# A change to a kernel

A Trainium2 kernel in raw Bass. Each change is traced through the code before it is run; then its result is given, and at the end why.

## The inputs

From the reference program:

~~~python
D_MODEL = 1024
BATCH = 1
SEQ = 512
DEPTH = 2
DEC_BATCH = 1
DEC_SEQ = 64
PAST_LEN = 256
CHUNK = 64
Q_BLOCK = 128
N_EVEN = (DEPTH + 1) // 2
N_ODD = DEPTH // 2
DEEP_ALPHA = (2.0 * DEPTH) ** 0.25
DEEP_BETA = (8.0 * DEPTH) ** -0.25
EPS = 1e-6
D_FF = 2816
GDN_H = 4
GDN_DK = 128
GDN_DV = 128
GDN_CONV = 4
GDN_QKV = GDN_H * (2 * GDN_DK + GDN_DV)
MLA_H = 4
MLA_NOPE = 128
MLA_ROPE = 64
MLA_V = 128
MLA_Q_LORA = 256
MLA_KV_LORA = 128
MLA_SCALE = (MLA_NOPE + MLA_ROPE) ** -0.5
ROPE_THETA = 10000.0
OFF_Z = GDN_QKV
OFF_B = OFF_Z + GDN_H * GDN_DV
OFF_A = OFF_B + GDN_H
OFF_QA = OFF_A + GDN_H
OFF_KVA = OFF_QA + MLA_Q_LORA
IN_COLS = OFF_KVA + MLA_KV_LORA + MLA_ROPE
MIX_OUT = GDN_H * GDN_DV + MLA_H * MLA_V
S5_M = 16
S5_G = D_MODEL // S5_M
S5_P = 64
kernel_name = 'hybrid_streaming_gdn_mla_s5'
~~~

The reference program's inputs, by name, type and shape:

~~~text
x_prompt: float32 [1, 512, 1024]
x_sample: float32 [1, 64, 1024]
c_prompt: float32 [1, 1024]
c_sample: float32 [1, 1024]
cache_mla_latent: float32 [1, 1, 256, 128]
cache_mla_krope: float32 [1, 1, 256, 64]
state_gdn: float32 [1, 1, 4, 128, 128]
state_gdn_conv: float32 [1, 1, 3, 1536]
state_s5_re: float32 [1, 1, 64, 64]
state_s5_im: float32 [1, 1, 64, 64]
w_ada: float32 [2, 1024, 9216]
b_ada: float32 [2, 9216]
ln_g: float32 [2, 3, 1024]
ln_b: float32 [2, 3, 1024]
w_ff_in: float32 [2, 2, 1024, 5632]
w_ff_out: float32 [2, 2, 2816, 1024]
w_mix_in: float32 [1, 1024, 2504]
gdn_conv_w: float32 [1, 4, 1536]
gdn_a_log: float32 [1, 4]
gdn_dt_bias: float32 [1, 4]
gdn_norm_w: float32 [1, 128]
mla_q_norm: float32 [1, 256]
mla_w_q_b: float32 [1, 256, 768]
mla_kv_norm: float32 [1, 128]
mla_w_kv_b: float32 [1, 128, 1024]
w_mix_out: float32 [1, 1024, 1024]
s5_lambda_re: float32 [1, 64, 64]
s5_lambda_im: float32 [1, 64, 64]
s5_log_dt: float32 [1, 64]
s5_b_re: float32 [1, 64, 64, 16]
s5_b_im: float32 [1, 64, 64, 16]
s5_c_re: float32 [1, 64, 16, 64]
s5_c_im: float32 [1, 64, 16, 64]
s5_d: float32 [1, 1024]
s5_w_glu: float32 [1, 1024, 1024]
s5_w_out: float32 [1, 1024, 1024]
~~~

## The kernel

This version passes the check below. Parts that the changes do not touch are left out, as marked.

~~~python
from contextlib import ExitStack
import numpy as np
import concourse.bass as bass
from concourse import mybir
F32 = mybir.dt.float32
F32R = mybir.dt.float32r
ALU = mybir.AluOpType
ACT = mybir.ActivationFunctionType
AX = mybir.AxisListType
P = 128
D = 1024
KD = D // P
SEQ, DEC = 512, 64
TOKENS = SEQ + DEC
# ... lines 15 to 31 left out
HEADS = 4
SUB = 8
NC = TOKENS // SUB
# ... lines 35 to 41 left out
MLA_SCALE = float((128 + 64) ** -0.5)
# ... lines 43 to 49 left out
C_RNS = C_ALOG + 1
# ... lines 51 to 67 left out
class Chain:
    def __init__(self, eng, sem):
        self.eng, self.sem, self.n = eng, sem, 0
    def step(self, ins):
        self.n += 1
        ins.then_inc(self.sem, 1)
        self.eng.wait_ge(self.sem, self.n)
def trunk(nc, i, o):
# ... lines 76 to 137 left out
    ps = nc.alloc_psum_tensor("ps", [P, 8, 512], F32)
# ... lines 139 to 192 left out
    def split_hi(act, g):
# ... lines 194 to 196 left out
        act.activation(w_hi[:, g % NS, 0:WIDTH[g]], w_raw[:, g % NS, 0:WIDTH[g]], ACT.Copy).then_inc(s_whi, 1)
    def split_lo(dve, g):
# ... lines 199 to 202 left out
        dve.tensor_tensor(w_lo[:, g % NS, 0:WIDTH[g]], w_raw[:, g % NS, 0:WIDTH[g]],
                          w_hi[:, g % NS, 0:WIDTH[g]].bitcast(F32), ALU.subtract).then_inc(s_wlo, 1)
    def three(pe, out, wh, wl, mh, ml, start, stop):
        m = None
        for n_, (w, mv) in enumerate(((wh, mh), (wh, ml), (wl, mh))):
# ... lines 208 to 212 left out
        for n_, (w, mv) in enumerate(((wh, mh), (wh, ml), (wl, mh))):
# ... lines 214 to 217 left out
    def keep_warm(pe, bank_, count):
        w = w_hi[:, first["mla"] % NS, :]
        for _ in range(count):
            pe.matmul(ps[:, bank_, :], w[:, 0:P], w[:, P:P + 512], start=True, stop=True)
# ... lines 222 to 325 left out
    def ffn_vector(dve, f):
        site = (0, 2, 3, 5)[f]
        stages = s5_parameter_stages_vector(dve) if f == 2 else {}
        for s, (j0, n) in enumerate(SEGS):
            g0, h0 = first[f"in{f}{s}"], FT * f + j0
            for b in range(n):
# ... lines 332 to 338 left out
                dve.tensor_tensor(h_lo[:, b, :], hf[:, b % 2, :], h_hi[:, b, :].bitcast(F32),
                                  ALU.subtract).then_inc(s_hl, 1)
# ... lines 341 to 395 left out
    def ln_scalar(act, name, n):
        g_next = done(name)
        sq, ln_std, _ = ln_tiles(n)
        for a in range(2):
# ... lines 400 to 410 left out
            for k in range(KD):
                act.wait_ge(s_nrm, ln_count(n, a, k))
                act.activation(half(x, k, a), half(x, k, a), ACT.Identity, scale=ln_g[:, n, k:k + 1],
# ... lines 414 to 416 left out
    def u_scalar(act, n, a, between={}):
# ... lines 418 to 421 left out
        for k in range(KD):
# ... lines 423 to 426 left out
            act.activation(u_full(n)[:, k, lo:hi], x[:, k, lo:hi], ACT.Identity, scale=u_scale[:, n, k, 0:1],
                           bias=u_shift[:, n, k, 0:1]).then_inc(s_uf, 1)
            if n != 4:
                wait_modulated(act, n, a, k)
                act.activation(half(u_hi, k, a), half(u_f32, k, a), ACT.Copy).then_inc(s_uhi, 1)
# ... lines 432 to 441 left out
    def u_gpsimd(pool, n):
        for a in range(2):
            for k in range(KD):
                pool.wait_ge(s_uhi, ln_count(nth(n), a, k))
                pool.tensor_tensor(half(u_lo, k, a), half(u_f32, k, a), half(u_hi, k, a).bitcast(F32),
                                   ALU.subtract).then_inc(s_up, 1)
# ... lines 448 to 451 left out
    def ln_vector(dve, name, n):
# ... lines 453 to 461 left out
        for a in range(2):
# ... lines 463 to 467 left out
            for k in range(KD):
                dve.tensor_tensor(half(x, k, a), half(x, k, a), pair(1)[:, a, :], ALU.subtract).then_inc(s_cen, 1)
# ... lines 470 to 559 left out
    def scale_vector(dve, n):
        link = chains["dve"].step
        shift, scale = mod[:, 3 * n, :, :], mod[:, 3 * n + 1, :, :]
# ... lines 563 to 565 left out
        link(with_bias(dve, 3 * n + 1, scale))
        if n == 0:
            dve.tensor_scalar(u_scale[:, 0, :, :], scale, 1.0, None, ALU.add)
# ... lines 569 to 573 left out
        link(dve.tensor_scalar(scale, scale, 1.0, None, ALU.add))
        dve.tensor_tensor(u_scale[:, n, :, :], scale, g, ALU.mult)
        link(dve.tensor_tensor(u_shift[:, n, :, :], scale, b, ALU.mult))
# ... lines 577 to 589 left out
    kd = rd("kd", [P, 5 * HEADS, P])
# ... lines 591 to 605 left out
    ctok = ru2("ctok", [P, 5, P])
    ge = ru2("ge", [P, HEADS, 10])
    KP0 = ru2.at
    names = ("kp", "vp", "dl", "xi", "zi", "ys", "cm")
    BYTES = HEADS * P * 4
    places = (E1 + QT * TOKENS * 4, E1 + QT * TOKENS * 4 + BYTES, RM0, RM0 + BYTES, KV0, A0 + 20480, A0 + 20480 + BYTES)
    sets = [[ru2(n, [P, HEADS, P]) for n in names],
# ... lines 613 to 649 left out
    s_col = sem("frame_columns_ready")
    s_g1 = [sem(f"block_gram_ready_{w}") for w in range(2)]
    s_dx = [sem(f"block_exponents_ready_{w}") for w in range(2)]
    s_de = [sem(f"block_decays_ready_{w}") for w in range(2)]
    s_kv = [sem(f"block_scaled_ready_{w}") for w in range(2)]
    s_cm = [sem(f"level_part_ready_{w}") for w in range(2)]
# ... lines 656 to 658 left out
    s_xz = [sem(f"level_inverse_ready_{w}") for w in range(2)]
    s_uw = [sem(f"block_solution_ready_{w}") for w in range(2)]
# ... lines 661 to 691 left out
    def mix_in_scalar(act):
        def evacuate(r, m_, dst_p0, dst_p1, dst_s):
            src = pair(2 * r + m_)
            act.activation(dst_p0, src[:, 0:1, :], ACT.Copy)
            act.activation(dst_p1, src[:, 1:2, 0:SEQ - HALF], ACT.Copy)
            return act.activation(dst_s, src[:, 1:2, SEQ - HALF:HALF], ACT.Copy)
# ... lines 698 to 715 left out
        for b in range(4):
            split_hi(act, g_in + 8 + b)
            act.wait_ge(s_blk, g_in + 7 + b)
            for m_ in range(2):
                last = act.activation(halves(dest[2 * b + m_]), pair(2 * (b % 2) + m_), ACT.Copy)
            last.then_inc(s_evac, 1)
    def mix_in_vector(dve):
# ... lines 723 to 726 left out
        W = PADW - 3
        for b in range(6):
            split_lo(dve, g_in + b + 2)
            dve.wait_ge(s_evac, g_in + b + 1)
            for m_ in range(2):
# ... lines 732 to 734 left out
                for a in range(CONV):
                    wcol = cols[:, C_CONV + 4 * t + a:C_CONV + 4 * t + a + 1]
                    if a:
                        dve.wait_ge(s_conv, 4 * t + a)
                        ins = dve.scalar_tensor_tensor(out=ctmp[:, m_, 0:W], in0=xp[:, t, a:a + W],
                                                       scalar=wcol, in1=ctmp[:, m_, 0:W],
                                                       op0=ALU.mult, op1=ALU.add)
                    else:
                        ins = dve.tensor_scalar(ctmp[:, m_, 0:W], xp[:, t, 0:W], wcol, None, ALU.mult)
                    ins.then_inc(s_conv, 1)
# ... lines 745 to 749 left out
    def norms_scalar(act):
        act.wait_ge(s_qkv, QT)
        act.wait_ge(s_evac, g_in + 10)
        step = lambda ins, n_: (ins.then_inc(s_ga, 1), act.wait_ge(s_ga, n_))
        gates = (lambda: act.activation(rows[0:4, :], misc[64:68, :], ACT.Sigmoid),
                 lambda: act.activation(t1[0:4, :], misc[96:100, :], ACT.Identity, bias=cols[96:100, C_DT:C_DT + 1]),
                 lambda: act.activation(t2[0:4, :], t1[0:4, :], ACT.Abs),
                 lambda: act.activation(t2[0:4, :], t2[0:4, :], ACT.Exp, scale=-1.0),
                 lambda: act.activation(t2[0:4, :], t2[0:4, :], ACT.Ln, bias=1.0),
                 lambda: act.activation(cols[0:4, C_ALOG:C_ALOG + 1], cols[0:4, C_ALOG:C_ALOG + 1], ACT.Exp))
        act.wait_ge(s_gv, 1)
        for n_ in range(11):
# ... lines 762 to 767 left out
        step(act.activation(rows[32:36, :], gcum[0:4, :], ACT.Copy), 7)
        step(act.activation(t3[0:4, :], gcum[0:4, :], ACT.Exp), 8)
        step(act.activation(rows[96:100, :], t1[0:4, :], ACT.Exp), 9)
        act.wait_ge(s_nss, 11)
        act.activation(halves(rstd[0:10, :]), pair(0)[0:10], ACT.Sqrt, bias=cols[0:10, C_RNB:C_RNB + 1],
                       scale=cols[0:10, C_RNS:C_RNS + 1]).then_inc(s_nst, 1)
    def norms_vector(dve):
        dve.wait_ge(s_qkv, QT)
        dve.wait_ge(s_out, 32)
        dve.memset(ckv[:, KEYS:KPAD], 0.0)
        dve.memset(rm[0:4, :], 1.0)
        dve.memset(rows[:, :], 0.0).then_inc(s_gv, 1)
        dve.wait_ge(s_gv, 1)
        dve.memset(rm[0:4, :].rearrange("p (c t) -> p c t", t=CH)[:, :, 0:1], 0.0).then_inc(s_gv, 1)
        dve.wait_ge(s_ga, 6)
        dve.scalar_tensor_tensor(out=t1[0:4, :], in0=t1[0:4, :], scalar=0.0, in1=t2[0:4, :], op0=ALU.max,
                                 op1=ALU.add).then_inc(s_gv, 1)
        dve.wait_ge(s_gv, 3)
        dve.tensor_scalar(t1[0:4, :], t1[0:4, :], cols[0:4, C_ALOG:C_ALOG + 1], -1.0, ALU.mult,
                          ALU.mult).then_inc(s_dve, 1)
        chains["dve"].n += 1
        dve.wait_ge(s_dve, chains["dve"].n)
        dve.tensor_tensor_scan(gcum[0:4, :], rm[0:4, :], t1[0:4, :], 0.0, ALU.mult, ALU.add).then_inc(s_gv, 1)
        dve.wait_ge(s_gv, 4)
        g3 = gcum[0:4, :].rearrange("p (c t) -> p c t", t=CH)
        dve.tensor_tensor(t1[0:4, :].rearrange("p (c t) -> p c t", t=CH),
                          g3[:, :, CH - 1:CH].broadcast_to([4, 9, CH]), g3, ALU.subtract).then_inc(s_gv, 1)
        dve.wait_ge(s_ga, 9)
        dve.tensor_tensor(rows[64:68, :], rows[0:4, :], t3[0:4, :], ALU.mult).then_inc(s_gv, 1)
        dve.wait_ge(s_nst, 1)
        dve.reciprocal(rn[0:10, :], rstd[0:10, :]).then_inc(s_rn, 1)
        for j in range(10):
            dve.wait_ge(s_rb, j + 1)
            spread = pair(1 + j % 3)
            if j < 8:
                ins = dve.tensor_tensor(halves(qkv[:, j, :]), halves(qkv[:, j, :]), spread, ALU.mult)
            elif j == 8:
                for m_ in range(2):
                    ins = dve.scalar_tensor_tensor(out=halves(qa[:, m_, :]), in0=halves(qa[:, m_, :]),
                                                   scalar=cols[:, C_QN + m_:C_QN + m_ + 1], in1=spread,
                                                   op0=ALU.mult, op1=ALU.mult)
            else:
                ins = dve.scalar_tensor_tensor(out=halves(ckv[:, 0:TOKENS]), in0=halves(kvraw[:, :]),
                                               scalar=cols[:, C_KVN:C_KVN + 1], in1=spread,
                                               op0=ALU.mult, op1=ALU.mult)
            ins.then_inc(s_ru, 1)
        dve.wait_ge(s_ct, 1)
        dve.tensor_copy(ctok[:, 0:4, :], ps[:, 0, :].rearrange("p (b c) -> p b c", b=4))
        dve.tensor_copy(ctok[0:64, 4, :], ps[0:64, 1, 0:P]).then_inc(s_col, 1)
        dve.wait_ge(s_ru, 10)
        dve.wait_ge(s_col, 1)
    def norms_tensor(pe):
        pe.wait_ge(s_evac, g_in + 10)
        for n_ in range(11):
            pe.wait_ge(s_nsq, n_ + 1)
            j = NORM_ROW[n_]
            for a in range(2):
                m = pe.matmul(pair(0)[0:16, a, :], onecol[:, 15 - j:31 - j], halves(sqm[:, n_ % 2, :])[:, a, :],
                              start=n_ == 0, stop=n_ == 10)
            m.then_inc(s_nss, 1)
        pe.wait_ge(s_wlo, g_mla + 1)
        keep_warm(pe, 7, 22)
        pe.wait_ge(s_rn, 1)
        for j in range(10):
            if j >= 3:
                pe.wait_ge(s_ru, j - 2)
            for a in range(2):
                m = pe.matmul(pair(1 + j % 3)[:, a, :], ident[0:10, j:j + 1].broadcast_to([10, P]),
                              halves(rn[0:10, :])[:, a, :], start=True, stop=True)
            m.then_inc(s_rb, 1)
        pe.wait_ge(s_gv, 6)
        pe.wait_ge(s_ru, 10)
        for b, t0, n_ in BLK:
            m = pe.transpose(ps[0:n_, b // 4, (b % 4) * P:(b % 4) * P + P], rows[:, t0:t0 + n_], ident[:, :])
        m.then_inc(s_ct, 1)
    def bank(n_, rows_=P, width=P):
        return ps[0:rows_, n_, 0:HEADS * P].rearrange("p (h c) -> p h c", h=HEADS)[:, :, 0:width]
    PAIRS_OF_BLOCKS = [BLK[0:2], BLK[2:4], BLK[4:5]]
    LEVELS = 6
    def level_banks(w):
        return (5, 6, 7) if w == 0 else (0, 1, 2)
    def scan_beside(j, lv):
        return 4 * (j - 1) + lv - 1 if j and lv <= 4 else None
    def block_of_chunk_done(eng, c):
        b = c // 2
        eng.wait_ge(s_bd[b % 2], b // 2 + 1)
    def gdn_tensor(pe):
# ... lines 855 to 862 stand in the diff
            q, k, v = (lambda h, i_=i_: qkv[:, 4 * i_ + h, t0:t0 + n_] for i_ in range(3))
            for h in range(HEADS):
                m = pe.matmul(bank(0, P, n_)[:, h, :], ident[0:4, h:h + 1].broadcast_to([4, P]),
                              gcum[0:4, t0:t0 + n_], start=True, stop=True)
            m.then_inc(s_g1[w], 1)
# ... lines 868 to 887 stand in the diff
            m.then_inc(s_y[w], 1)
        def updates(b, n_, lv):
            w, j = b % 2, b // 2
            xi, ys = sets[w][3], sets[w][5]
            pe.wait_ge(s_ys[w], (LEVELS - 1) * j + lv)
            for h in range(HEADS):
                m = pe.matmul(bank(level_banks(w)[1], n_, n_)[:, h, :], xi[0:n_, h, 0:n_], ys[0:n_, h, 0:n_],
                              start=True, stop=True)
            if lv < LEVELS - 1:
                for h in range(HEADS):
                    m = pe.matmul(bank(level_banks(w)[2], n_, n_)[:, h, :], ys[0:n_, h, 0:n_],
                                  xi[0:n_, h, 0:n_], start=True, stop=True)
            m.then_inc(s_zx[w], 1)
        def solution(b, n_, paired):
            w, j = b % 2, b // 2
            kp, vp, zi = sets[w][0], sets[w][1], sets[w][4]
            if j:
                pe.wait_ge(s_st, 4 * j + 1)
                pe.wait_ge(s_oc, 4 * j)
            pe.wait_ge(s_xz[w], LEVELS * (j + 1))
            pe.wait_ge(s_kv[w], j + 1)
            if w:
                pe.wait_ge(s_bd[0], j + 1)
            elif paired:
                pe.wait_ge(s_kv[1], j + 1)
            for h in range(HEADS):
                m = pe.matmul(bank(3, n_)[:, h, :], zi[0:n_, h, 0:n_], vp[0:n_, h, :], start=True, stop=True)
            for h in range(HEADS):
                m = pe.matmul(bank(4, P, n_)[:, h, :], kp[0:n_, h, :], zi[0:n_, h, 0:n_], start=True, stop=True)
            m.then_inc(s_uw[w], 1)
        pe.wait_ge(s_col, 1)
        for j, blocks in enumerate(PAIRS_OF_BLOCKS):
            for b, t0, n_ in blocks:
                gram(b, t0, n_)
                first_product(b, n_, 0)
            for lv in range(1, LEVELS):
                c = scan_beside(j, lv)
                for b, t0, n_ in blocks:
                    first_product(b, n_, lv)
                if c is not None:
                    if lv == 1:
                        pe.wait_ge(s_kv[blocks[-1][0] % 2], j + 1)
                    chunk_state(pe, c)
                for b, t0, n_ in blocks:
                    updates(b, n_, lv)
                if c is not None:
                    chunk_output(pe, c)
                if len(blocks) == 1:
                    keep_warm(pe, 1, 3)
# ... lines 937 to 959 stand in the diff
                if scan_beside(j_, lv) is not None:
                    chunk_copy(act, scan_beside(j_, lv))
            for b, t0, n_ in blocks:
                w, j = b % 2, b // 2
                act.wait_ge(s_uw[w], j + 1)
                act.activation(uv[0:n_, 4 * b:4 * b + 4, :], bank(3, n_), ACT.Copy)
                act.activation(wt[:, 4 * b:4 * b + 4, 0:n_], bank(4, P, n_), ACT.Copy).then_inc(s_bd[w], 1)
    def gdn_vector(dve):
        link = chains["dve"].step
# ... lines 969 to 1001 stand in the diff
            if lv:
                dve.wait_ge(s_y[w], LEVELS * j + lv)
            dve.tensor_tensor(cm[0:n_, :, 0:n_], dl[0:n_, :, 0:n_], mask(lv, n_), ALU.mult).then_inc(s_cm[w], 1)
        def start(b, n_):
            w, j = b % 2, b // 2
# ... lines 1007 to 1017 stand in the diff
        def update(b, n_, lv):
            w, j = b % 2, b // 2
            xi, zi = sets[w][3], sets[w][4]
            _, zb, xb = level_banks(w)
            dve.wait_ge(s_zx[w], (LEVELS - 1) * j + lv)
            if lv < LEVELS - 1:
                dve.tensor_tensor(xi[0:n_, :, 0:n_], xi[0:n_, :, 0:n_], bank(xb, n_, n_), ALU.subtract)
            dve.tensor_tensor(zi[0:n_, :, 0:n_], zi[0:n_, :, 0:n_], bank(zb, n_, n_),
                              ALU.subtract).then_inc(s_xz[w], 1)
            dve.wait_ge(s_xz[w], LEVELS * j + lv + 1)
        dve.wait_ge(s_blk, g_mla)
        dve.memset(st[:, 0, :, :], 0.0).then_inc(s_st, 1)
        for j, blocks in enumerate(PAIRS_OF_BLOCKS):
            for b, t0, n_ in blocks:
                scaled(b, t0, n_)
# ... lines 1033 to 1038 stand in the diff
                    chunk_update(dve, c)
                for b, t0, n_ in blocks:
                    update(b, n_, lv)
                    if lv + 1 < LEVELS:
                        part(b, n_, lv + 1)
                if c is not None:
                    chunk_next_state(dve, c)
    def chunk(c):
        b = c // 2
        r0 = (c % 2) * CH
        return b, r0, 1 if c == 8 else 0
    def chunk_state(pe, c):
        b, r0, s = chunk(c)
        tok = slice(c * CH, c * CH + CH)
        block_of_chunk_done(pe, c)
        pe.wait_ge(s_st, c + 1)
        if c == 8:
            pe.wait_ge(s_s0, 16)
        for h in range(HEADS):
            m = pe.matmul(ps[r0:r0 + CH, 3, h * P:h * P + P], wt[:, 4 * b + h, r0:r0 + CH], st[:, s, h, :],
                          start=True, stop=True)
        m.then_inc(s_sw, 1)
        if c >= 1:
            pe.wait_ge(s_oc, c)
        for h in range(HEADS):
            pe.matmul(chunk_out(h), st_old(c)[:, h, :], qg[:, h, tok], start=h == 0, stop=False)
    def chunk_out(h):
        return ps[:, 4, h * CH:h * CH + CH]
    def chunk_output(pe, c):
        b, r0, s = chunk(c)
        pe.wait_ge(s_su, c + 1)
        for h in range(HEADS):
            m = pe.matmul(bank(3)[:, h, :], kd[r0:r0 + CH, 4 * b + h, :], uu[r0:r0 + CH, c % 2, h, :],
                          start=True, stop=True)
        m.then_inc(s_ku, 1)
        for h in range(HEADS):
            m = pe.matmul(chunk_out(h), uu[r0:r0 + CH, c % 2, h, :], pt[r0:r0 + CH, 4 * b + h, r0:r0 + CH],
                          start=False, stop=h == HEADS - 1)
        m.then_inc(s_so, 1)
    def chunk_update(dve, c):
        b, r0, s = chunk(c)
        block_of_chunk_done(dve, c)
        dve.wait_ge(s_sw, c + 1)
        if c >= 2:
            dve.wait_ge(s_so, c - 1)
        rows_ = slice(r0, r0 + CH)
        dve.tensor_tensor(uu[rows_, c % 2, :, :], uv[rows_, 4 * b:4 * b + 4, :],
                          ps[rows_, 3, :].rearrange("p (h c) -> p h c", h=HEADS), ALU.subtract).then_inc(s_su, 1)
    def chunk_next_state(dve, c):
        s = chunk(c)[2]
        dve.wait_ge(s_ku, c + 1)
        if c:
            dve.wait_ge(s_st, c + 1)
        for h in range(HEADS):
            ins = dve.scalar_tensor_tensor(out=st[:, s, h, :], in0=st[:, s, h, :], scalar=ge[:, h, c:c + 1],
                                           in1=bank(3)[:, h, :], op0=ALU.mult, op1=ALU.add)
        ins.then_inc(s_st, 1)
    def chunk_copy(act, c):
        act.wait_ge(s_so, c + 1)
        act.activation(og[:, :, c * CH:c * CH + CH],
                       ps[:, 4, 0:HEADS * CH].rearrange("p (h t) -> p h t", h=HEADS), ACT.Copy).then_inc(s_oc, 1)
    def scan_tensor(pe):
        keep_warm(pe, 1, 3)
        chunk_state(pe, 8)
        keep_warm(pe, 1, 3)
        chunk_output(pe, 8)
        keep_warm(pe, 1, 6)
    def scan_vector(dve):
        chunk_update(dve, 8)
        dve.wait_ge(s_s0, 16)
        chunk_next_state(dve, 8)
        dve.wait_ge(s_st, 10)
    def st_old(c):
        return st[:, chunk(c)[2], :, :]
    def scan_scalar(act):
        act.activation(zg[:, :, :], zg[:, :, :], ACT.Silu).then_inc(s_zs, 1)
        chunk_copy(act, 8)
    def onorm_scalar(act):
        act.wait_ge(s_oc, 9)
        for h in range(HEADS):
# ... lines 1119 to 1122 left out
        act.activation(halves(rows[0:4, :]), pair(0)[0:4], ACT.Sqrt, bias=cols[0:4, C_OEPS:C_OEPS + 1],
                       scale=1.0 / P).then_inc(s_nst, 1)
        for h in range(HEADS):
# ... lines 1126 to 1128 left out
            act.activation(u_hi[:, h, :], og[:, h, :], ACT.Copy).then_inc(s_oh, 1)
    def onorm_tensor(pe):
# ... lines 1131 to 1137 left out
        keep_warm(pe, 7, 20)
# ... lines 1139 to 1146 left out
    def onorm_vector(dve):
# ... lines 1148 to 1154 left out
        def low(h):
            dve.wait_ge(s_ru, 10 + h + 1)
            dve.wait_ge(s_oh, h + 1)
            dve.tensor_tensor(u_lo[:, h, :], og[:, h, :], u_hi[:, h, :].bitcast(F32), ALU.subtract).then_inc(s_ol, 1)
# ... lines 1159 to 1191 left out
    def mla_tensor(pe):
        keep_warm(pe, 0, 20)
# ... lines 1194 to 1218 left out
        for n_, (w, src) in enumerate(((swap[:, 0, :], qr[:, 0, :]), (swap[:, 0, :], qr[:, 1, :]),
                                       (swap[0:64, 1, :], misc[0:64, :]), (swap[0:64, 2, :], misc[0:64, :]))):
# ... lines 1221 to 1224 left out
        keep_warm(pe, 0, 14)
        pe.wait_ge(s_kr, 3)
        for n in range(NU + 2):
# ... lines 1228 to 1236 left out
            if n < 10:
                keep_warm(pe, 6, 3)
# ... lines 1239 to 1260 left out
    def mla_scalar(act):
# ... lines 1262 to 1264 left out
        for m_ in range(2):
            act.activation(cq_hi[:, m_, :], qa[:, m_, :], ACT.Copy).then_inc(s_ch, 1)
        act.activation(ck_hi[:, :], ckv[:, :], ACT.Copy).then_inc(s_ch, 1)
        for m_ in range(6):
            act.wait_ge(s_mp if m_ < 5 else s_blk, m_ + 1 if m_ < 5 else g_mla + 1)
            dst = qn[:, m_, :] if m_ < 4 else qr[:, m_ - 4, :]
            act.activation(halves(dst), pair(m_ % 4), ACT.Copy).then_inc(s_me if m_ < 5 else s_evac, 1)
        split_hi(act, g_mla + 2)
        for h in range(HEADS):
            act.wait_ge(s_mp, 6 + h)
            act.activation(kn[:, h, :].rearrange("p (a t) -> p a t", a=2), ps[:, 2 * h:2 * h + 2, 0:KPAD // 2],
                           ACT.Copy).then_inc(s_me, 1)
        act.wait_ge(s_ol, 4)
        for t in range(7):
            act.wait_ge(s_mp if t < 6 else s_blk, 10 + t if t < 6 else g_mla + 2)
            act.activation(vt[:, t, :], ps[:, t, :], ACT.Copy).then_inc(s_me if t < 6 else s_evac, 1)
        split_hi(act, g_mla + 3)
        for n in range(NU + 2):
            if n < NU:
# ... lines 1284 to 1287 left out
                act.activation(pp[0:nq, n % 2, 0:nk], ps[0:nq, n % 2, 0:nk], ACT.Exp, bias=sm[0:nq, 1, n:n + 1],
                               scale=MLA_SCALE, accum_out=sm[0:nq, 2, n:n + 1]).then_inc(s_sx, 1)
            if 1 <= n <= NU:
# ... lines 1291 to 1297 left out
                ins = act.activation(ppt[:, u % 2, 0:full, 0:nq], src[:, 0:full, 0:nq], ACT.Copy)
                if nk % P:
                    ins = act.activation(ppt[0:nk % P, u % 2, full, 0:nq], src[0:nk % P, full, 0:nq], ACT.Copy)
                ins.then_inc(s_pc, 1)
            if n >= 2 and n % 4 == 1:
# ... lines 1303 to 1305 left out
                act.activation(u_hi[:, 4:8, q0:q0 + nq],
                               ps[:, 4 + gi % 2, 0:HEADS * nq].rearrange("p (h t) -> p h t", h=HEADS),
                               ACT.Copy).then_inc(s_oh, 1)
    def mla_vector(dve):
        link = chains["dve"].step
        for m_ in range(2):
            dve.wait_ge(s_ch, m_ + 1)
            dve.tensor_tensor(cq_lo[:, m_, :], qa[:, m_, :], cq_hi[:, m_, :].bitcast(F32),
                              ALU.subtract).then_inc(s_cl, 1)
        dve.wait_ge(s_ch, 3)
        dve.tensor_tensor(ck_lo[:, :], ckv[:, :], ck_hi[:, :].bitcast(F32), ALU.subtract).then_inc(s_cl, 1)
# ... lines 1317 to 1329 left out
        for n in range(NU + 2):
# ... lines 1331 to 1345 left out
            if n >= 2 and n % 4 == 1:
# ... lines 1347 to 1349 left out
                dve.tensor_tensor(u_lo[:, 4:8, q0:q0 + nq],
                                  ps[:, 4 + gi % 2, 0:HEADS * nq].rearrange("p (h t) -> p h t", h=HEADS),
                                  u_hi[:, 4:8, q0:q0 + nq].bitcast(F32), ALU.subtract).then_inc(s_ol, 1)
# ... lines 1353 to 1432 left out
    lag_rows = nc.dram_tensor("lag_rows", [KD, P, LAG0 + P], F32, kind="Internal").ap()
    end_matrices = nc.dram_tensor("end_matrices", [KD, P, 2, 4, P], F32, kind="Internal").ap()
    output_matrices = nc.dram_tensor("output_matrices", [KD, P, 2, 4, SUB + 1, 16], F32, kind="Internal").ap()
# ... lines 1436 to 1498 left out
    def turns(eng, link, a, r):
        link(eng.tensor_scalar(r, a, float(1 / (2 * np.pi)), BIG, ALU.mult, ALU.add))
        link(eng.tensor_scalar(r, r, BIG, None, ALU.subtract))
    def without_turns(eng, link, a, r):
        link(eng.scalar_tensor_tensor(out=a, in0=r, scalar=-C1, in1=a, op0=ALU.mult, op1=ALU.add))
        link(eng.scalar_tensor_tensor(out=a, in0=r, scalar=-C2, in1=a, op0=ALU.mult, op1=ALU.add))
        link(eng.tensor_scalar(a, a, -CLIP, CLIP, ALU.max, ALU.min))
    def one(v):
# ... lines 1507 to 1534 left out
    def s5_parameter_stages_vector(dve):
        link = chains["s5"].step
        lr, li = par[:, 0, :], par[:, 1, :]
        theta = par[:, 2, :]
        dt, lrdt, th, k1, cr, ci, den, t0, radius = (sc[:, n, :] for n in range(9))
        tt = lambda out, a, b, op: dve.tensor_tensor(out, a, b, op)
        W = SUB + 1
        p3 = lambda t, w: t[:, 0:PAIRS * w].rearrange("p (q j) -> p q j", j=w)
        def one_frame():
# ... lines 1544 to 1549 left out
            turns(dve, link, th, t0)
            without_turns(dve, link, th, t0)
            link(tt(p3(ang, W), one(th).broadcast_to([P, PAIRS, W]), power_row(0, W), ALU.mult))
            link(tt(pw[:, 0, :, :], one(lrdt).broadcast_to([P, PAIRS, W]), power_row(0, W), ALU.mult))
# ... lines 1554 to 1562 left out
        def input_matrix():
# ... lines 1564 to 1568 left out
            link(dve.tensor_scalar(t0, ar, -1.0, None, ALU.add))
            link(tt(cr, t0, lr, ALU.mult))
# ... lines 1571 to 1574 left out
            link(tt(k1, t0, li, ALU.mult))
            link(tt(ci, ci, k1, ALU.subtract))
            link(tt(ci, ci, den, ALU.mult))
            crb, cib = (one(v).broadcast_to([P, PAIRS, 16]) for v in (cr, ci))
# ... lines 1579 to 1583 left out
            tt(bb[:, 0, :, :], bb[:, 0, :, :], tq, ALU.subtract)
            link(tt(bb[:, 1, :, :], bb[:, 1, :, :], tr, ALU.add))
        def last_states():
# ... lines 1587 to 1590 left out
            link(tt(t0, ai, h_re, ALU.mult))
            tt(ah[:, 0, :], ah[:, 0, :], k1, ALU.subtract)
            link(tt(ah[:, 1, :], ah[:, 1, :], t0, ALU.add))
# ... lines 1594 to 1612 left out
        def end_matrix(n):
            if n:
                dve.wait_ge(s_bs, 16 * n)
            outer(n, SUB, bb, ALU.subtract, ALU.add,
                  [be_new[:, z, :, :].rearrange("p q (j c) -> p q j c", c=16) for z in range(2)], s_be)
        def output_matrix(n):
            if n:
                dve.wait_ge(s_ws, 16 * n)
            outer(n, SUB + 1, c_par, ALU.add, ALU.subtract, [wm_new[:, z, :, :, :] for z in range(2)], s_w5)
        def turning_angles():
            dve.memset(bp[:, :, :, :], 0.0).then_inc(s_pv5, 1)
            link(tt(rot[:, 1, :, :], one(theta).broadcast_to([P, PAIRS, NC]), power_row(17, NC), ALU.mult))
# ... lines 1625 to 1629 left out
        def decay():
            link(dve.tensor_copy(rho[:, :, :], one(radius).broadcast_to([P, PAIRS, NC])))
# ... lines 1632 to 1640 left out
    def s5_parameter_stages_scalar(act):
        step = lambda ins, n_: (ins.then_inc(s_pa, 1), act.wait_ge(s_pa, n_))
        def time_step():
            act.wait_ge(s_ada_t, 4 * ADA_UNITS)
            act.wait_ge(s_par, 16 * 5)
            step(act.activation(sc[:, 0, :], par[:, 2, :], ACT.Exp), 1)
        def powers():
# ... lines 1648 to 1650 left out
            act.activation(pw[:, 0, :, :], pw[:, 0, :, :], ACT.Exp)
            step(act.activation(pw[:, 1, :, :], a3, ACT.Sin), 2)
            step(act.activation(r3, a3, ACT.Abs), 3)
            step(act.activation(r3, r3, ACT.Sin, scale=-1.0, bias=cols[:, C_HPI:C_HPI + 1]), 4)
        def input_pairs():
            act.wait_ge(s_pv5, 2)
            for z in range(2):
                for h in range(2):
                    rows_ = slice(64 * h, 64 * h + 64)
                    act.activation(bp[rows_, z, :, 16 * h:16 * h + 16], bb[rows_, z, :, :], ACT.Copy).then_inc(s_bp, 1)
        def frame():
# ... lines 1662 to 1664 left out
            step(act.activation(rot[:, 0, :, :], rot[:, 0, :, :], ACT.Sin, scale=-1.0,
                                bias=cols[:, C_HPI:C_HPI + 1]), 6)
        return {"out20": {1: time_step, 2: powers}, "out21": {1: input_pairs, 5: frame}}
    def s5_vector(dve):
        link = chains["s5"].step
        tt = lambda out, a, b, op: dve.tensor_tensor(out, a, b, op)
        def states(n):
# ... lines 1672 to 1681 left out
            link(tt(bz[:, 1, :, :], bz[:, 1, :, :], tb[:, :, :], ALU.subtract))
            link(tt(bz[:, :, :, NCP], bz[:, :, :, NCP], ah[:, :, q], ALU.add))
            for z in range(2):
                ins = dve.tensor_tensor_scan(zz[:, z, :, :].rearrange("p q c -> p (q c)"),
                                             rho[:, q, :].rearrange("p q c -> p (q c)"),
                                             bz[:, z, :, :].rearrange("p q c -> p (q c)"), 0.0, ALU.mult, ALU.add)
            link(ins)
# ... lines 1689 to 1695 left out
            tt(x_re, x_re, ta[:, :, :], ALU.subtract)
# ... lines 1697 to 1701 left out
        def low(k):
            dve.wait_ge(s_yh, k + 1)
            tt(u_lo[:, k, :], uf[:, k, :], u_hi[:, k, :].bitcast(F32), ALU.subtract).then_inc(s_yl, 1)
# ... lines 1705 to 1712 left out
        for b in range(4):
            for m_ in range(2):
# ... lines 1715 to 1721 left out
                tt(h_lo[:, k, :], hf[:, m_, :], glu_hi(k).bitcast(F32), ALU.subtract).then_inc(s_gl, 1)
# ... lines 1723 to 1729 left out
    def s5_end_matrix_copy(act, n):
# ... lines 1731 to 1733 left out
        act.activation(eb[:, n % 2, :, :, :].rearrange("p z q c -> p z (q c)"), ps[:, 2:4, :],
                       ACT.Copy).then_inc(s_eb, 1)
    def s5_lag_copy(act, n):
        if n:
            act.wait_ge(s_hs, 16 * n)
        act.activation(hst[:, LAG0:LAG0 + P], ps[:, 0, 4 * NC:4 * NC + P], ACT.Copy).then_inc(s_hc, 1)
    def s5_frames_copy(act, n):
# ... lines 1741 to 1743 left out
        for a in range(2):
            ins = act.activation(u3[0:NC, n % 2, :, 64 * a:64 * a + 64].rearrange("p g (s m) -> p g s m", m=16),
                                 ps[0:NC, a, :].rearrange("p (s g m) -> p g s m", s=4, g=8), ACT.Copy)
        ins.then_inc(s_u3, 1)
    def s5_regrouped_copy(act, n):
# ... lines 1749 to 1752 left out
        act.activation(u2[:, n % 2, :, :].rearrange("p (a g) c -> p a (g c)", a=2), ps[:, 0:2, 0:4 * NC],
                       ACT.Copy).then_inc(s_u2, 1)
# ... lines 1755 to 1761 left out
    def s5_scalar(act):
# ... lines 1763 to 1767 left out
        def high(k):
            act.wait_ge(s_yg, k + 1)
            act.activation(u_hi[:, k, :], uf[:, k, :], ACT.Copy).then_inc(s_yh, 1)
        def output_copy(u):
# ... lines 1772 to 1774 left out
            for a in range(2):
                ins = act.activation(
                    y3[0:NC, u % 2, :, :].rearrange("p t (q a m) -> p t q a m", a=2, m=16)[:, :, :, a, :],
                    ps[0:NC, 4 + a, :].rearrange("p (q t m) -> p t q m", q=4, t=SUB), ACT.Copy)
            ins.then_inc(s_y3, 1)
# ... lines 1780 to 1800 left out
        for b in range(4):
            act.wait_ge(s_blk, g0 + b + 1)
            for m_ in range(2):
                if b >= 1:
                    act.wait_ge(s_gl, 2 * b + m_ - 1)
                ins = act.activation(halves(sg[:, m_, :]), pair(2 * (b % 2) + m_), ACT.Sigmoid)
                ins.then_inc(s_gs, 1)
# ... lines 1808 to 2066 left out
def kernel(**inputs):
# ... lines 2068 to 2094 left out
    aps = {k: nc.dram_tensor(f"in_{k}", v.shape, mybir.dt.from_np(v.dtype), kind="ExternalInput").ap()
           for k, v in a.items()}
    outs = {k: nc.dram_tensor(f"out_{k}", s, F32, kind="ExternalOutput").ap() for k, s in OUTS.items()}
# ... lines 2098 to 2101 left out
~~~

## The check

Each version is built for the chip and then run in the instruction-level simulator with its race detector on. The run must end, and the outputs must be finite and agree with the reference within bounds. A version can fail by a data race, a semaphore race, a deadlock, NaN or inf, wrong values, a read of memory that it has not written, or a refusal by the build. The simulator fills memory that was never written with NaN and refuses most reads of bytes that still belong to an earlier tile.

## Change 1, to the kernel above

~~~diff
--- before.py
+++ after.py
@@ -855,8 +855,8 @@
         def gram(b, t0, n_):
             w, j = b % 2, b // 2
             if w:
-                pe.wait_ge(s_kv[0], j + 1)
-                pe.wait_ge(s_xz[0], LEVELS * j + 1)
+                pe.wait_ge(s_de[0], 3 * j + 2)
+                pe.wait_ge(s_cm[0], LEVELS * j + 1)
             elif j:
                 pe.wait_ge(s_bd[0], j)
                 pe.wait_ge(s_bd[1], j)
@@ -868,20 +868,26 @@
             for h in range(HEADS):
                 m = pe.matmul(bank(1, n_, n_)[:, h, :], k(h), k(h), start=True, stop=True)
             m.then_inc(s_g1[w], 1)
+            if w:
+                pe.wait_ge(s_xz[0], LEVELS * j + 1)
             for h in range(HEADS):
                 m = pe.matmul(bank(2, n_, n_)[:, h, :], k(h), q(h), start=True, stop=True)
             m.then_inc(s_g1[w], 1)
+            if w:
+                pe.wait_ge(s_kv[0], j + 1)
             for i_, f in ((3, k), (4, v)):
                 for h in range(HEADS):
                     m = pe.transpose(bank(i_, n_)[:, h, :], f(h), ident[:, :])
                 m.then_inc(s_g1[w], 1)
-            keep_warm(pe, 7, 18)
+            keep_warm(pe, 7, 6)
         def first_product(b, n_, lv):
             w, j = b % 2, b // 2
             zi, cm = sets[w][4], sets[w][6]
             pe.wait_ge(s_cm[w], LEVELS * j + lv + 1)
             if lv:
                 pe.wait_ge(s_xz[w], LEVELS * j + lv)
+            elif w:
+                pe.wait_ge(s_de[w], 3 * j + 2)
             for h in range(HEADS):
                 m = pe.matmul(bank(level_banks(w)[0], n_, n_)[:, h, :], cm[0:n_, h, 0:n_],
                               zi[0:n_, h, 0:n_] if lv else ident[0:n_, 0:n_], start=True, stop=True)
@@ -937,23 +943,40 @@
             for b, t0, n_ in blocks:
                 solution(b, n_, len(blocks) == 2)
     def gdn_scalar(act):
+        def keyed(b, n_):
+            w, j = b % 2, b // 2
+            kp, vp = sets[w][0:2]
+            col = lambda kind, h: ctok[0:n_, b, 32 * kind + h:32 * kind + h + 1]
+            if j:
+                act.wait_ge(s_uw[w], j)
+            act.wait_ge(s_g1[w], 5 * j + 4)
+            for h in range(HEADS):
+                act.activation(kp[0:n_, h, :], bank(3, n_)[:, h, :], ACT.Copy, scale=col(2, h))
+            for h in range(HEADS):
+                act.activation(kd[0:n_, 4 * b + h, :], bank(3, n_)[:, h, :], ACT.Copy, scale=col(3, h))
+            act.wait_ge(s_g1[w], 5 * j + 5)
+            for h in range(HEADS):
+                ins = act.activation(vp[0:n_, h, :], bank(4, n_)[:, h, :], ACT.Copy, scale=col(0, h))
+            ins.then_inc(s_kv[w], 1)
+        act.wait_ge(s_col, 1)
         for j_, blocks in enumerate(PAIRS_OF_BLOCKS):
             for b, t0, n_ in blocks:
                 w, j = b % 2, b // 2
                 dl, ys = sets[w][2], sets[w][5]
-                act.wait_ge(s_g1[w], 5 * j + 1)
+                act.wait_ge(s_dx[w], 3 * j + 1)
+                act.activation(dl[0:n_, :, 0:n_], dl[0:n_, :, 0:n_], ACT.Exp, scale=-1.0).then_inc(s_de[w], 1)
+                act.wait_ge(s_dx[w], 3 * j + 2)
                 if j:
                     act.wait_ge(s_zx[w], (LEVELS - 1) * j)
                 act.activation(ys[:, :, 0:n_], bank(0, P, n_), ACT.Exp).then_inc(s_de[w], 1)
-                act.wait_ge(s_dx[w], 2 * j + 1)
-                act.activation(dl[0:n_, :, 0:n_], dl[0:n_, :, 0:n_], ACT.Exp, scale=-1.0)
                 act.activation(pt[0:n_, 4 * b:4 * b + 4, 0:n_], pt[0:n_, 4 * b:4 * b + 4, 0:n_],
                                ACT.Exp).then_inc(s_de[w], 1)
+                keyed(b, n_)
             for lv in range(1, LEVELS):
                 for b, t0, n_ in blocks:
                     w, j = b % 2, b // 2
                     if lv == 1:
-                        act.wait_ge(s_dx[w], 2 * j + 2)
+                        act.wait_ge(s_dx[w], 3 * j + 3)
                     act.wait_ge(s_y[w], LEVELS * j + lv + 1)
                     act.activation(sets[w][5][0:n_, :, 0:n_], bank(level_banks(w)[0], n_, n_),
                                    ACT.Copy).then_inc(s_ys[w], 1)
@@ -969,33 +992,33 @@
         mask = lambda m_, n_: masks[0:n_, m_:m_ + 1, 0:n_].broadcast_to([n_, HEADS, n_])
         def scaled(b, t0, n_):
             w, j = b % 2, b // 2
-            kp, vp, dl, xi, zi, ys, cm = sets[w]
+            dl = sets[w][2]
             col = lambda kind, h: ctok[0:n_, b, 32 * kind + h:32 * kind + h + 1]
             if j:
                 dve.wait_ge(s_uw[w], j)
             dve.wait_ge(s_g1[w], 5 * j + 1)
-            dve.wait_ge(s_de[w], 2 * j + 1)
             for h in range(HEADS):
-                dve.tensor_scalar(dl[0:n_, h, 0:n_], bank(0, n_, n_)[:, h, :], col(1, h), 0.0, ALU.subtract, ALU.max)
+                ins = dve.tensor_scalar(dl[0:n_, h, 0:n_], bank(0, n_, n_)[:, h, :], col(1, h), 0.0, ALU.subtract,
+                                        ALU.max)
+            ins.then_inc(s_dx[w], 1)
             for h in range(HEADS):
                 ins = dve.tensor_scalar(pt[0:n_, 4 * b + h, 0:n_], bank(0, n_, n_)[:, h, :], col(1, h), 0.0,
                                         ALU.subtract, ALU.min)
             ins.then_inc(s_dx[w], 1)
+            dve.wait_ge(s_g1[w], 5 * j + 2)
+            dve.wait_ge(s_de[w], 3 * j + 1)
+            for h in range(HEADS):
+                ins = dve.scalar_tensor_tensor(out=dl[0:n_, h, 0:n_], in0=bank(1, n_, n_)[:, h, :], scalar=col(0, h),
+                                               in1=dl[0:n_, h, 0:n_], op0=ALU.mult, op1=ALU.mult)
+            link(ins)
+        def decayed(b, t0, n_):
+            w, j = b % 2, b // 2
+            ys = sets[w][5]
+            dve.wait_ge(s_de[w], 3 * j + 2)
             dve.tensor_copy(ge[:, :, 2 * b:2 * b + n_ // CH],
                             ys[:, :, 0:n_].rearrange("p h (c t) -> p h c t", t=CH)[:, :, :, CH - 1])
             dve.tensor_tensor(qg[:, :, t0:t0 + n_], qkv[:, 0:4, t0:t0 + n_], ys[:, :, 0:n_],
                               ALU.mult).then_inc(s_dx[w], 1)
-            dve.wait_ge(s_g1[w], 5 * j + 5)
-            for h in range(HEADS):
-                dve.tensor_scalar(kp[0:n_, h, :], bank(3, n_)[:, h, :], col(2, h), None, ALU.mult)
-                dve.tensor_scalar(kd[0:n_, 4 * b + h, :], bank(3, n_)[:, h, :], col(3, h), None, ALU.mult)
-                ins = dve.tensor_scalar(vp[0:n_, h, :], bank(4, n_)[:, h, :], col(0, h), None, ALU.mult)
-            ins.then_inc(s_kv[w], 1)
-            dve.wait_ge(s_de[w], 2 * j + 2)
-            for h in range(HEADS):
-                ins = dve.scalar_tensor_tensor(out=dl[0:n_, h, 0:n_], in0=bank(1, n_, n_)[:, h, :], scalar=col(0, h),
-                                               in1=dl[0:n_, h, 0:n_], op0=ALU.mult, op1=ALU.mult)
-            link(ins)
         def part(b, n_, lv):
             w, j = b % 2, b // 2
             dl, cm = sets[w][2], sets[w][6]
@@ -1007,11 +1030,13 @@
             xi, zi, cm = sets[w][3], sets[w][4], sets[w][6]
             pts = pt[0:n_, 4 * b:4 * b + 4, 0:n_]
             one = ident[0:n_, 0:n_].rearrange("p (a c) -> p a c", a=1).broadcast_to([n_, HEADS, n_])
+            dve.wait_ge(s_cm[w], LEVELS * j + 1)
+            dve.tensor_tensor(xi[0:n_, :, 0:n_], one, cm[0:n_, :, 0:n_], ALU.subtract)
+            dve.wait_ge(s_g1[w], 5 * j + 3)
+            dve.wait_ge(s_de[w], 3 * j + 3)
             link(dve.tensor_tensor(pts, bank(2, n_, n_), pts, ALU.mult))
-            link(dve.tensor_tensor(pts, pts, mask(6, n_), ALU.mult))
-            dve.wait_ge(s_cm[w], LEVELS * j + 1)
+            dve.tensor_tensor(pts, pts, mask(6, n_), ALU.mult)
             dve.wait_ge(s_y[w], LEVELS * j + 1)
-            dve.tensor_tensor(xi[0:n_, :, 0:n_], one, cm[0:n_, :, 0:n_], ALU.subtract)
             dve.tensor_tensor(zi[0:n_, :, 0:n_], one, bank(level_banks(w)[0], n_, n_),
                               ALU.subtract).then_inc(s_xz[w], 1)
             dve.wait_ge(s_xz[w], LEVELS * j + 1)
@@ -1033,6 +1058,7 @@
                 part(b, n_, 0)
                 start(b, n_)
                 part(b, n_, 1)
+                decayed(b, t0, n_)
             for lv in range(1, LEVELS):
                 c = scan_beside(j, lv)
                 if c is not None:
~~~

### Trace

1. The diff, in its order.
- `gram`, w=1: the opening waits become `s_de[0]` and `s_cm[0]`; `s_xz[0]` moves before bank 2, `s_kv[0]` before banks 3 and 4. `keep_warm` on bank 7 goes from 18 to 6.
- `first_product`: a new wait on `s_de[w]` at lv 0 for w=1 (bank 0).
- `gdn_scalar`: new `keyed` writes kp, kd, vp on ScalarE from banks 3 and 4 and increments `s_kv`; new wait on `s_col`; the three Exps are reordered, each with its own `s_de` count; the `s_dx` counts go from 2 to 3 per block.
- `scaled`: split; dl, pt and the dl product remain; kp/kd/vp leave VectorE; ge and qg go to `decayed`.
- `start`: xi moves forward, with new waits on `s_g1` and `s_de`; one `link` goes.
- Main loop: `decayed` comes after `part(b, n_, 1)`.

2. Semaphore counts. `s_dx[w]` gets dl (3j+1), pt (3j+2) and qg (3j+3), all from VectorE. `s_de[w]` gets dl (3j+1), ys (3j+2) and pt (3j+3), all from ScalarE. At j=0 the waits are 1, 2, 3; at j=1 they are 4, 5, 6; at j=2, with w=0 only, 7, 8, 9. `s_g1` gets five per block, for banks 0 to 4. `s_kv` gets one per block, now from ScalarE only. `s_cm` and `s_xz` get six per block: lv 0 to 5, and `start` plus five `update` calls. The printed waits agree. One incrementing engine for each leaves no ambiguous wait.

3. Bank 0 across blocks. Can `gram(1)` overwrite bank 0 while block 0 still reads it? The readers are dl and pt on VectorE and ys on ScalarE. `gram(1)` waits `s_de[0] >= 3 * j + 2`, which is ys; ys itself followed `act.wait_ge(s_dx[w], 3 * j + 2)`, which is pt, and dl comes before pt on the same queue, which the Trainium skill calls strict FIFO for VectorE and ScalarE. All three readers are done. The same wait keeps ScalarE's read of bank 0 apart from VectorE's reads, so no bank collision is left there.

4. Bank 1. Its reader is the `scalar_tensor_tensor` into dl. It is followed by `link(ins)`, then `part(b, n_, 0)` with `s_cm` at 6j+1. `gram(1)` waits for exactly that before its first matmul, so bank 1 is free. The new `s_g1 >= 5 * j + 2` covers the read itself.

5. Bank 2. Its reader is the pts multiply in `start`, after `s_g1 >= 5 * j + 3`. It is linked before the zi instruction that raises `s_xz`, and `gram(1)` waits `s_xz[0] >= LEVELS * j + 1` before its bank 2 matmuls.

6. Banks 3 and 4. The new readers are the ScalarE copies in `keyed`: bank 3 after `s_g1` 5j+4, bank 4 after 5j+5. TensorE may fill bank 4 while ScalarE reads bank 3; those are different banks. `gram(1)` waits `s_kv[0] >= j + 1`, raised by the last vp copy, behind the kp and kd copies on that queue. For the scan, `chunk_state` at lv 1 waits `s_kv` of the last block, and ScalarE runs `keyed` for block 0 first. For j=2, `gram(4)` follows a `solution` that waited `s_st >= 5` and `s_oc >= 4`, so the readers of chunks 0 to 3 have finished. Closed.

7. Level banks of w=1 are 0, 1, 2. `first_product(1, n_, 0)` writes bank 0 while ScalarE may still be reading it for ys, because `s_cm[1]` now needs only the dl Exp. The added `pe.wait_ge(s_de[w], 3 * j + 2)` covers that read. For w=0 the output is bank 5, so no such wait is needed. `updates` writes banks 1 and 2 after `s_ys`, which follows `first_product` at lv 1 and hence `s_xz[1]`; both reads are past.

8. Bank 7 `keep_warm` in `gram(1)` now runs before anything of w=0 is written there: `updates` for block 0 comes later on TensorE. For j=1, `gram(2)` waited for both `s_bd`, so the old `update` reads of bank 7 are past. At j=0 `norms_tensor` waited `s_ru >= 10`, covering pair(3), banks 6 and 7.

9. Does a cycle exist? First trip:
- TensorE runs all of `gram(0)` without waiting on block work.
- VectorE: dl, pt (`s_dx` 1, 2), then `s_de[0]` 1.
- ScalarE gives 1, 2, 3, then runs `keyed(0)`, whose `s_g1[0]` 4 and 5 come from the finished `gram(0)`.
- VectorE raises `s_cm[0]` 1, TensorE runs `first_product(0)`, `s_y[0]` 1 lets zi through to `s_xz[0]` 1.
- `part` at lv 1 and `decayed` (`s_de[0]` 2) follow.
- `gram(1)` needs `s_xz[0]` 1 and `s_kv[0]` 1, both reachable.
- Block 1 repeats: ScalarE is past `keyed(0)` and supplies `s_de[1]`; `keyed(1)` waits `s_g1[1]` 5, which TensorE reaches without it.
- At lv 1 ScalarE waits `s_dx` 3, raised by `decayed`, which precedes VectorE's level loop.

At j=1 the chunk waits sit only in the level loop, as before. At j=2 there is one block and the w=1 waits vanish. No cycle.

10. ys lifetime. ScalarE writes ys, `decayed` reads it, the lv 1 copy overwrites it. The read raises `s_dx` 3j+3 and the overwrite waits for it. On the next j the Exp waits `s_zx >= 5j`, past the last TensorE read. Closed.

11. dl and pt lifetime. The dl write no longer waits `s_de`. Its former readers are VectorE's own dl product and `part`, and the ScalarE Exp of the previous j, which `s_de` already ordered. ScalarE's dl Exp may run while VectorE writes pt; these are different buffers. pts waits `s_de` 3j+3 before its read.

12. The removed `link` after the mask multiply: does TensorE's read in `chunk_output` still follow it? zi comes next on the FIFO and raises `s_xz`; TensorE waits that. The first multiply keeps its `link`, so the same-engine read after write is covered, as the Trainium skill asks. xi reads cm after `s_cm` 6j+1.

13. kp, vp, kd and ctok on ScalarE. ctok is written by two VectorE copies; `act.wait_ge(s_col, 1)` follows both. kp and vp of the previous j are read by `solution`, and `s_uw[w] >= j` is waited. kd reaches `chunk_output` through `s_bd`, raised later by ScalarE. qg reaches TensorE through `s_dx` 3j+3, ScalarE's lv 1 wait, then `s_bd`.

14. Set 1 lies over earlier buffers (`E1`, `RM0`, `KV0`, `A0`). Their former owners are partly left out. `s_col` stands after the whole of `norms_vector`, and TensorE passed `s_ru` 10 and raised `s_ct`, so the printed readers of rm and kvraw are past. What ScalarE runs between `norms_scalar` and `gdn_scalar` is left out.

15. Operands. `activation(..., ACT.Copy, scale=col)` takes a [n_,1] SBUF pointer and a PSUM input; the Trainium skill allows a per-partition pointer scale in ACTIVATE. ScalarE may read PSUM. kinds 2, 3, 0 go to kp, kd, vp as before, so the values agree.

16. Weighing. No fault is found. The riskiest new access is the `first_product(1, n_, 0)` write of bank 0 beside ScalarE's ys read, closed by `pe.wait_ge(s_de[w], 3 * j + 2)`; next comes `keyed` on banks 3 and 4, closed by `s_kv`. What remains is the builder's treatment of Copy with a pointer scale, and aliases in lines left out. The forecast is that the version passes.

Verdict before the run: it passes the check (chance of passing: 85 in 100).

### Result

The version passed the check. It also gave the right result on a Trainium2 chip.

## Why change 1 passed

A near version failed with a data race:

~~~text
PsumBankConflict: PSUM bank conflict (core 0): PE WRITE(ps) and the earlier Activation READ(ps) both use PSUM bank 0, partitions 0-31, and nothing orders them: the earlier instruction is Activation instruction #272 and engine PE is only synchronized with Activation instructions through #271.
Prior Instruction I-1531 : ACT Activation wait:S[block_exponents_ready_1]>=2 out=[dt.float32@ys2_121_set:[[512, 128], [1, 512]]] in=[dt.float32@ps_set:[[4096, 128], [1, 512]], 0, 1, 0] func=ActivationFunctionType.Exp  update:S[block_decays_ready_1]++1
[cut]
~~~

From that version to this one:

~~~diff
--- before.py
+++ after.py
@@ -887,4 +887,6 @@
             if lv:
                 pe.wait_ge(s_xz[w], LEVELS * j + lv)
+            elif w:
+                pe.wait_ge(s_de[w], 3 * j + 2)
             for h in range(HEADS):
                 m = pe.matmul(bank(level_banks(w)[0], n_, n_)[:, h, :], cm[0:n_, h, 0:n_],
~~~

The tightest place is PSUM bank 0 in block w=1. `level_banks(1)` is (0, 1, 2), so `first_product(1, n_, 0)` writes the bank from which ScalarE reads the exponents for `ys`.

The older order ran the `ys` Exp first, and VectorE waited for it before writing `dl`, so `s_cm` implied it. Change 1 runs the `dl` Exp first: the `dl` product needs only `s_de` 3j+1, and `s_cm[1]` follows from that. TensorE's wait on `s_cm` therefore covers the `dl` Exp but not the `ys` Exp. The line `pe.wait_ge(s_de[w], 3 * j + 2)` covers the second.

The near version lacks exactly those two lines. Its message names a PE write and Activation #272, an Exp from `ps` to `ys2_121_set` that waits `block_exponents_ready_1` >= 2 and increments `block_decays_ready_1`: the `ys` Exp at j=0. PE was ordered only through #271, which by the code is likely the `dl` Exp.

The deciding rule, that two engines on one PSUM bank and quadrant must be ordered, comes from the Trainium skill's PSUM page and from the message. The passing version also ran correctly on a chip; the near version on a chip is not run.

The trace in hindsight. The forecast was right, and step 7 decided it: it found that `s_cm[1]` "now needs only the dl Exp" and named the wait that closes bank 0, which is the pair in the near version's message. Steps 3 to 6 close the other bank reuses correctly.

No step's conclusion proves false. Step 9 says too much with "the chunk waits sit only in the level loop": for nonzero `j`, `solution` also waits on `s_st` and `s_oc` after that loop. Both counts are raised by the chunk work inside the loop, so no cycle follows. Step 8 takes `pair(3)` as banks 6 and 7, though the definition of `pair` is left out, and step 14 rests partly on left-out owners of the overlaid buffers. The pass settles step 16's doubts for this run: the build accepted Copy with a pointer scale, and no alias fault appeared.

To carry over. When a change reorders one engine's reads of a PSUM bank and splits their semaphore counts, check for every later writer of that bank that its wait still covers the last read, since a wait that used to imply it may now cover only an earlier instruction.
